# A change to a kernel

A Trainium2 kernel in Tile. Each change is traced through the code before it is run; then its result is given, and at the end why.

## The inputs

From the reference program:

~~~python
D_MODEL = 1024
BATCH = 1
SEQ = 256
DEPTH = 1
HEAD_DIM = 64
A_Q_HEADS = 8
A_KV_HEADS = 2
A_GROUP = A_Q_HEADS // A_KV_HEADS
B_HEADS = 4
B_V_DIM = 2 * HEAD_DIM
A_Q = A_Q_HEADS * HEAD_DIM
A_KV = A_KV_HEADS * HEAD_DIM
B_QK = B_HEADS * 2 * HEAD_DIM
B_V = B_HEADS * B_V_DIM
MIX_WIDTH = A_Q + B_V
IN_WIDTH = A_Q + 2 * A_KV + 2 * B_QK + B_V
D_FF = 4 * D_MODEL
GRID_W = 64
ROPE_THETA = 10000.0
REL_BUCKETS = 32
REL_MAX_DIST = 128
Q_BLOCK = 128
EPS = 1e-6
D_FF_2 = 2816
MLSTM_HEADS = 4
MLSTM_DQK = 128
MLSTM_DV = 256
MLSTM_CHUNK = 64
CONV_WIDTH = 4
FOX_HEADS = 16
FOX_DH = 64
FOX_BLOCK = 128
N_MOD = 9
MLSTM_QK = MLSTM_HEADS * MLSTM_DQK
MLSTM_V = MLSTM_HEADS * MLSTM_DV
FOX_W = FOX_HEADS * FOX_DH
MIX_SPLITS = (MLSTM_QK, MLSTM_QK, MLSTM_V, MLSTM_V, MLSTM_HEADS, MLSTM_HEADS, FOX_W, FOX_W, FOX_W, FOX_HEADS, D_MODEL, D_MODEL)
MIX_WIDTH_2 = 2 * MLSTM_QK + 2 * MLSTM_V + 2 * MLSTM_HEADS + 3 * FOX_W + FOX_HEADS + 2 * D_MODEL
def setup_inputs(seed=0):
    out = dict(first_inputs(seed))
    for name, value in second_inputs(seed + 1).items():
        if name != "x":
            out[name + "_2"] = value
    return out
def setup_inputs(seed=0):
    import zlib
    import numpy as np
    out = dict(_drawn_inputs(seed))
    spreads = {}
    factors = {'a_q_norm_g': 8.0,
     'a_k_norm_g': 8.0,
     'lambda_k1': 187.904,
     'lambda_q2': 7.536,
     'lambda_k2': 8.0,
     'b_ada_2': 6.011,
     'ffn1_norm_g_2': 8.0,
     'mix_norm_g_2': 8.0,
     'conv_w_2': 19.656,
     'conv_b_2': 200.0,
     'mlstm_norm_g_2': 55.491,
     'fox_q_norm_g_2': 8.0,
     'fox_k_norm_g_2': 8.0,
     'ffn2_norm_g_2': 8.0,
     'lambda_q1': 64.0}
    for name, (base, spread) in spreads.items():
        noise = np.random.default_rng([zlib.crc32(name.encode()), seed]).standard_normal(out[name].shape)
        drawn = base * np.exp(spread * noise) if base else spread * noise
        out[name] = __import__('jax').numpy.asarray(drawn.astype(out[name].dtype))
    for name, factor in factors.items():
        out[name] = (out[name] * factor).astype(out[name].dtype)
    return out
~~~

## The kernel

This version passes the check below. Parts that the changes do not touch are left out, as marked.

~~~python
import math
from collections import deque
from contextlib import ExitStack
import numpy as np
import concourse.bass as bass
import concourse.tile as tile
from concourse import bass_isa, mybir
from concourse._compat import with_exitstack
F32 = mybir.dt.float32
F32R = mybir.dt.float32r
BF16 = mybir.dt.bfloat16
AF = mybir.ActivationFunctionType
# ... lines 13 to 17 left out
P = 128
D = 1024
S = 256
FF2 = 2816
LAM0 = 0.8 - 0.6 * math.exp(0.0)
def constants():
# ... lines 24 to 32 left out
    onehot = np.zeros((32, 512), np.float32)
    onehot[bucket, np.arange(512)] = 1.0
    i = np.arange(P)
    ident = np.eye(P, dtype=np.float32)
# ... lines 37 to 42 left out
    packed = np.concatenate([mask_q, np.ascontiguousarray(mask_q.T), sel], axis=1)
    rope = np.concatenate([rope_c[:P], rope_c[P:], rope_s[:P], rope_s[P:]], axis=1)
    return {"ident": ident, "packed": np.ascontiguousarray(packed), "rope": np.ascontiguousarray(rope), "onehot": onehot}
def layout(a):
# ... lines 47 to 54 left out
    rows.append(np.concatenate([b, zero(b, P - N_GATE)], axis=-1))
    row = [a[n] for n in ("a_q_norm_g", "a_k_norm_g", "lambda_q1", "lambda_k1", "lambda_q2", "lambda_k2")]
    return {
        "rows": np.concatenate(rows, axis=0),
        "row": np.concatenate(row, axis=1),
        "gate_w": np.ascontiguousarray(apart(a["w_mix_2"])[0]),
# ... lines 61 to 63 left out
N_GATE = 68
C_MQ, C_MT, C_SEL, C_WIDTH = 0, 128, 256, 288
C_RC, C_RS = 0, 128
class Stream:
# ... lines 68 to 71 left out
        self.raw = {}
        self.out = {}
        self.n_load = self.n_split = 0
        self.live = 0
# ... lines 76 to 81 left out
            r = self.pool.tile([P, 2, 512], F32, tag="raw", name=f"raw{self.n_load}", bufs=self.RAW)
# ... lines 83 to 85 left out
    def split_to(self, i):
        nc = self.nc
        while self.n_split < min(i, len(self.items)):
            j = self.n_split
            w, k, c0, n, use, eng, room = self.items[j]
            if use is None and room is None and self.live == self.HL:
# ... lines 92 to 94 left out
            if use is not None:
                use(r, k, c0, n)
            else:
                if room is None:
                    hi = self.pool.tile([P, 2, 512], F32R, tag="hi", name=f"hi{j}", bufs=self.HL)
                    lo = self.pool.tile([P, 2, 512], F32R, tag="lo", name=f"lo{j}", bufs=self.HL)
                    self.live += 1
                else:
                    hi, lo = room()
                nc.scalar.activation(hi[:, :, :n], r[:, :, :n], AF.Copy)
                getattr(nc, eng).tensor_tensor(lo[:, :, :n], r[:, :, :n], hi[:, :, :n].bitcast(F32), ALU.subtract)
                self.out[j] = (hi, lo)
            self.n_split += 1
        self.load_to(self.n_split + self.RAW)
    def need(self, items):
        self.split_to(items[-1] + 1)
        assert self.n_split > items[-1]
    def done(self, items):
        for i in items:
            del self.out[i]
            if self.items[i][6] is None:
                self.live -= 1
@with_exitstack
def body(ctx: ExitStack, tc: tile.TileContext, a: dict, out: bass.AP):
    nc = tc.nc
    W = {k: v[0] for k, v in a.items() if k in _INS and k != "rel_bias"}
    const = ctx.enter_context(tc.tile_pool(name="const", bufs=1))
    wp = ctx.enter_context(tc.tile_pool(name="wp", bufs=1))
    big = ctx.enter_context(tc.tile_pool(name="big", bufs=10))
    modp = ctx.enter_context(tc.tile_pool(name="modp", bufs=4))
    scr = ctx.enter_context(tc.tile_pool(name="scr", bufs=3))
    sml = ctx.enter_context(tc.tile_pool(name="sml", bufs=4))
    dram = ctx.enter_context(tc.tile_pool(name="dram", bufs=1, space=bass.MemoryType.DRAM))
# ... lines 128 to 134 stand in the diff
        count[0] += 1
# ... lines 136 to 142 stand in the diff
        return scr.tile([P, 512], F32, tag="s512", name=name, bufs=bufs)
    def small(n, name="small"):
        return sml.tile([P, n], F32, tag=f"small{n}", name=name, bufs=6)
    def table(name):
        return tc.keep_in_program_order(nc.scalar.preload_act_table_set(name)).ins
    EXP, SILU, SIGM = "natural_log_exp_and_others", "silu_and_others", "sigmoid_and_others"
    table(EXP)
    x = const.tile([P, 2, D], F32, name="x")
    rows = s512("rows")[:, :P]
    nc.sync.dma_start(rows[:N_ROWS, :], a["rows"])
    ident = const.tile([P, P], F32, name="ident")
    nc.sync.dma_start(ident, a["ident"])
    ones = const.tile([P, P], F32, name="ones")
    nc.gpsimd.memset(ones, 1.0)
    psr = aux()
    for _ in range(7):
        nc.tensor.matmul(psr[:, :P], ones, ones, start=True, stop=True)
    for half in range(2):
        nc.sync.dma_start(x[:, 0, half * 512 : (half + 1) * 512], W["x"][0:P, half * 512 : (half + 1) * 512])
    def bcast(name):
        g = modp.tile([P, D], F32, tag="gB", name=name, bufs=1)
        nc.sync.dma_start(g, W[name].partition_broadcast(P))
        return g
    st = Stream(nc, wp)
    def chunk_items(w, k0, k1, c0, n, pool=(), rooms={}):
        return [st.add(w, k, c0, n, None, "gpsimd" if (k - k0) // 2 in pool else "vector", rooms.get(k)) for k in range(k0, k1, 2)]
    mha = const.tile([P, 16], F32, name="mha")
    nc.vector.memset(mha, -0.5)
    epsc = const.tile([P, 1], F32, name="epsc")
# ... lines 172 to 174 left out
    def rsqn(out_, in_, n, eps=None):
        nc.scalar.activation(out_, in_, AF.Ln, bias=epsc if eps is None else eps)
        nc.scalar.activation(out_, out_, AF.Exp, scale=-0.5)
        q = small(8, "newton")[:, :n]
        nc.vector.scalar_tensor_tensor(q, in_, EPS if eps is None else eps, out_, ALU.add, ALU.mult)
        nc.vector.scalar_tensor_tensor(q, q, -0.5, out_, ALU.mult, ALU.mult)
        nc.vector.scalar_tensor_tensor(out_, q, 1.5, out_, ALU.add, ALU.mult)
    def block(ps, xh, xl, k0, items, t, n, first, last, done=None, c0=0):
# ... lines 183 to 193 left out
        if done is None:
# ... lines 195 to 197 left out
    def operand(name, blocks=8):
        return [bigt([P, 4, 2, S], F32R, name) for _ in range(0, blocks, 4)]
# ... lines 200 to 243 left out
    def halves(dst, ps):
        for b in range(2):
            v = dst[:, b * S : (b + 1) * S]
            nc.scalar.activation(v, ps[b][:, S:], AF.Copy)
            nc.vector.tensor_tensor(v, v, ps[b][:, :S], ALU.add)
    def hl(src, X, k0):
        dh, dl = [X[k0 // 4][:, k0 % 4 : k0 % 4 + 2, i, :] for i in range(2)]
        v = src.rearrange("p (b q) -> p b q", b=2)
        nc.scalar.activation(dh, v, AF.Copy)
        nc.vector.tensor_tensor(dl, v, dh.bitcast(F32), ALU.subtract)
# ... lines 254 to 283 left out
    def fill(n=1):
        for _ in range(n):
            while filler:
                try:
                    next(filler[0])
                    break
                except StopIteration:
                    filler.popleft()
    def drain():
        while filler:
            fill()
    def to_hl(src, X, k0, t, nb=4, g=None):
        ps = aux()
        for b in range(nb):
            nc.tensor.transpose(ps[:, b * P : (b + 1) * P], src[:, b * P : (b + 1) * P], ident)
        v = ps[:, : nb * P].rearrange("p (b q) -> p b q", q=P)
        dh, dl = [X[k0 // 4][:, k0 % 4 : k0 % 4 + nb, i, t * P : (t + 1) * P] for i in range(2)]
        if g is None:
            nc.scalar.activation(dh, v, AF.Copy)
            nc.vector.tensor_tensor(dl, v, dh.bitcast(F32), ALU.subtract)
        else:
            nc.scalar.activation(dh, v, AF.Identity, bias=0.0, scale=g)
            nc.vector.scalar_tensor_tensor(dl, v, g, dh.bitcast(F32), ALU.mult, ALU.subtract)
    ssq = {}
    def sumsq(t, half):
        if half == 0:
            ssq[t] = small(2, "ssq")
        junk = s512("junk")
        nc.scalar.activation(junk, x[:, t, half * 512 : (half + 1) * 512], AF.Square, scale=1.0 / 32.0, accum_out=ssq[t][:, half : half + 1])
    def var_of(t):
        v = small(1, "var")
        nc.vector.tensor_scalar(v, ssq[t][:, 0:1], ssq[t][:, 1:2], EPS, ALU.add, ALU.add)
        return v
    def rstd_of(t):
        v = var_of(t)
        r = small(1, "rstd")
        rsq(r, v, 1)
        return r
    us = {}
    def xgain(t, half, g):
        us[t, half] = s512("u")
        c = slice(half * 512, (half + 1) * 512)
        nc.vector.tensor_tensor(us[t, half], x[:, t, c], g[:, c], ALU.mult)
    def xnorm(t, sh, X):
        r = rstd_of(t)
        for half in range(2):
            nc.vector.scalar_tensor_tensor(us[t, half], us[t, half], r, sh[:, half * 512 : (half + 1) * 512], ALU.mult, ALU.add)
        def pe():
            for half in range(2):
                to_hl(us[t, half], X, 4 * half, t)
        return pe
    def gained(t, half, g, X):
        ps = aux()
        for b in range(4):
            nc.tensor.transpose(ps[:, b * P : (b + 1) * P], x[:, t, (4 * half + b) * P : (4 * half + b + 1) * P], ident)
        dh, dl = [X[half][:, :, i, t * P : (t + 1) * P] for i in range(2)]
        for b in range(4):
# ... lines 341 to 358 stand in the diff
            r[:, :nh].unsqueeze(2).to_broadcast([P, nh, hd]),
            ALU.mult,
        )
    w_in = W["w_in"]
    mod = {}
    accs = {}
    def ada_items(m):
        def use(r, k, c0, n):
            o = c0 - m * D
            if k == 0 and o == 0:
                accs[m] = modp.tile([P, D], F32, tag="mod", name=f"macc{m}")
                nc.gpsimd.memset(accs[m], 0.0)
                nc.sync.dma_start(accs[m][0:1, :], W["b_ada_2"][m * D : (m + 1) * D].unsqueeze(0))
            for j in range(2):
                v = accs[m][:, o : o + n]
                p = s512("p")[:, :n]
                nc.scalar.activation(p, r[:, j, :n], AF.Identity, bias=0.0, scale=sc[:, k + j : k + j + 1])
                nc.gpsimd.tensor_tensor(v, v, p, ALU.add)
            if k == 6 and o + n == D:
                mod[m] = modp.tile([P, D], F32, tag="mod", name=f"mod{m}")
                nc.gpsimd.partition_all_reduce(mod[m], accs[m], P, bass_isa.ReduceOp.add)
                if m % 3 == 1:
                    g = bcast(("ffn1_norm_g_2", "mix_norm_g_2", "ffn2_norm_g_2")[m // 3])
                    nc.vector.scalar_tensor_tensor(mod[m], mod[m], 1.0, g, ALU.add, ALU.mult)
        return [(W["w_ada_2"], k, m * D + o, 512, use) for k in range(0, 8, 2) for o in (0, 512)]
    def add_ada(lst, n):
        for _ in range(n):
            if lst:
                st.add(*lst.pop(0))
    def spread(lst, w):
        t, n = sum(w), len(lst)
        at = iter([n * sum(w[: i + 1]) // t for i in range(len(w))])
# ... lines 391 to 397 stand in the diff
    def room_big():
        r = bigt([P, 2, 2, 512], F32R, "wbig")
        return r[:, 0], r[:, 1]
    def room_ph():
        r = ph.tile([P, 2, 2, 512], F32R, name="wph")
        return r[:, 0], r[:, 1]
    it_wo = []
    for kh, rooms in ((0, [room_big, room_big, room_ph]), (4, [])):
        it_wo.append([])
        for n in range(2):
            own = {k: rooms.pop(0) for k in (kh, kh + 2) if rooms}
            it_wo[-1].append(chunk_items(W["w_out"], kh, kh + 4, n * 512, 512, (), own))
        add_ada(ada, 1)
    def down_items(w, groups, last, nxt, n_rooms):
        its = []
        for k0, k1 in groups:
            its.append((k0, []))
            for n in range(2):
                its[-1][1].append(chunk_items(w, k0, k1, n * 512, 512))
                nxt()
        free = [room_big] * n_rooms
        fin = []
        for n in range(2):
            fin.append(chunk_items(w, *last, n * 512, 512, (), {k: free.pop() for k in range(*last, 2) if free}))
        return its, (last[0], fin)
    def ffn_items(w_i, w_o, nxt):
        its = []
# ... lines 425 to 432 left out
    it_up = []
    nxt = spread(ada, (0, 0, 0, 2, 2, 2, 2, 2, 2, 2, 2, 2, 0, 0))
    for c in range(8):
        it_up.append(chunk_items(W["w_up"], 0, 8, c * 512, 512))
        nxt()
    it_dn = down_items(W["w_down"], ((0, 8), (8, 16), (16, 26)), (26, 32), nxt, 6)
    it_f1i, it_f1o = ffn_items(W["ffn1_w_in_2"], W["ffn1_w_out_2"], spread(ada_items(3) + ada_items(4), (0, 0, 1, 1, 1, 1, 1, 1, 1, 1, 1, 1, 3, 3, 0, 0)))
    nxt = spread(ada_items(5) + ada_items(6) + ada_items(7), (0, 0, 1, 1, 1, 2, 1, 2, 1, 2, 1, 2, 1, 2, 1, 2, 4))
    it_mix = {}
    for nm, c0, cs in (
        ("vm", 1024, 2), ("qm", 0, 1), ("km", 512, 1), ("qf", 3080, 2), ("kf", 4104, 2), ("vf", 5128, 2),
        ("om", 2048, 2), ("gb", 7192, 2), ("ga", 6168, 2),
    ):
        it_mix[nm] = []
        for c in range(cs):
            it_mix[nm].append(chunk_items(W["w_mix_2"], 0, 8, c0 + c * 512, 512, (1, 3)))
            nxt()
    it_bb, it_ba = [], []
    for its, w in ((it_bb, "w_branch_b_2"), (it_ba, "w_branch_a_2")):
        for n in range(2):
            its.append(chunk_items(W[w], 0, 8, n * 512, 512))
            if w[-3] == "b" and n == 1:
                nxt()
    it_wo2, free = [], [room_big] * 2
    for n in range(2):
# ... lines 458 to 463 stand in the diff
    X = operand("X")
    xv = views(X)
    nc.tensor.transpose(psr[:, :N_ROWS], rows[:N_ROWS, :], ident[:N_ROWS, :N_ROWS])
    cols = const.tile([P, N_ROWS], F32, name="cols")
    nc.vector.tensor_copy(cols, psr[:, :N_ROWS])
    for t in range(2):
        for half in range(2):
            gained(t, half, R_GA, X)
        st.split_to(2 * t + 2)
    r1, e1 = const.tile([P, 2], F32, name="r1"), const.tile([P, 2], F32, name="e1")
    for t in range(2):
        for half in range(2):
            sumsq(t, half)
# ... lines 477 to 482 stand in the diff
    gbq, fqg, gbk = gq8[:, 0:1], gq8[:, 1:9], cols[:, R_BK : R_BK + 1]
    gsub = const.tile([P, 1], F32, name="gsub")
    nc.vector.tensor_scalar(gsub, cols[:, R_SUB : R_SUB + 1], 1.0 - LAM0, None, ALU.mult)
    def col(r, i):
        return cols[:, r + i : r + i + 1]
    row = s512("row")[:, :N_ROW]
    nc.sync.dma_start(row, a["row"][0].partition_broadcast(P))
    rope_t = s512("rope_t")[:, :256]
    nc.sync.dma_start(rope_t, a["rope"])
    gq = row[:, O_AQ:O_LAM].rearrange("p (w d) -> p w d", w=2)
    rc = ph.tile([P, 2, 2, 64], F32, name="rc")
    rs = ph.tile([P, 2, 2, 64], F32, name="rs")
# ... lines 495 to 501 stand in the diff
            for dst, o, g in ((rc, C_RC, gq), (rs, C_RS, gsw)):
                nc.vector.scalar_tensor_tensor(
                    dst[:, t, w, :], rope_t[:, o + t * 64 : o + (t + 1) * 64], f, g[:, w, :], ALU.mult, ALU.mult
                )
    nlam = const.tile([P, 1], F32, name="nlam")
    lt = ph.tile([P, 2, 64], F32, name="lt")
    ls = const.tile([P, 2], F32, name="ls")
    lv = row[:, O_LAM:N_ROW].rearrange("p (a b d) -> p a b d", a=2, b=2)
    nc.vector.tensor_tensor(lt, lv[:, :, 0, :], lv[:, :, 1, :], ALU.mult)
    nc.vector.tensor_reduce(ls, lt, AX, ALU.add)
    nc.scalar.activation(ls, ls, AF.Exp)
    nc.vector.tensor_scalar(nlam, ls[:, 1:2], ls[:, 0:1], LAM0, ALU.subtract, ALU.subtract)
    va = ph.tile([P, 2, P], F32, name="va")
    kaT = ph.tile([P, S], F32, name="kaT")
    def rope(nrm, t, w, nh, dst):
        n = nh * 64
        m1, m2 = s512("m1"), s512("m2")
        c = rc[:, t, w, :].unsqueeze(1).to_broadcast([P, nh, 64])
        nc.vector.tensor_tensor(m1[:, :n].rearrange("p (h d) -> p h d", d=64), nrm, c, ALU.mult)
        nv = nrm.rearrange("p h (a b c) -> p h a b c", a=2, b=2)
        mv = m2[:, :n].rearrange("p (h a b c) -> p h a b c", a=2, b=2, c=16)
        sv = rs[:, t, w, :].rearrange("p (a b c) -> p a b c", a=2, b=2)
        for b in range(2):
            s_ = sv[:, :, b, :].unsqueeze(1).to_broadcast([P, nh, 2, 16])
            nc.vector.tensor_tensor(mv[:, :, :, b, :], nv[:, :, :, 1 - b, :], s_, ALU.mult)
        g = dst.shape[1]
        nc.vector.tensor_tensor(
            dst, m1[:, :n].rearrange("p (g j d) -> p g j d", g=g, d=64), m2[:, :n].rearrange("p (g j d) -> p g j d", g=g, d=64), ALU.add
        )
    def ev_kava(t, ps):
        nc.scalar.activation(va[:, t, :], ps[:, 128:256], AF.Identity, bias=0.0, scale=r1[:, t : t + 1])
        kn, kr = s512("kn"), s512("kr")
        head_norm(ps[:, :128], 2, 64, kn[:, :128], eps=e1[:, t : t + 1])
        rope(kn[:, :128].rearrange("p (h d) -> p h d", d=64), t, 1, 2, kr[:, :128].rearrange("p (g j d) -> p g j d", g=1, d=64))
        def pe():
            p2 = aux()
            nc.tensor.transpose(p2[:, :P], kr[:, :P], ident)
# ... lines 539 to 551 stand in the diff
                nc.tensor.transpose(p2[:, b * P : (b + 1) * P], qr[:, b * P : (b + 1) * P], ident)
            nc.scalar.activation(qaT[:, :, t * P : (t + 1) * P], p2.rearrange("p (b q) -> p b q", q=P), AF.Copy)
        later.append(pe)
    kbT = bigt([P, 4, S], F32, "kbT")
    qbT = bigt([P, 4, S], F32, "qbT")
    vb = bigt([P, 2, 512], F32, "vb")
    def ev_b(dst, g):
        def f(t, ps):
            kn = s512("kn")
            head_norm(ps, 8, 64, kn, eps=e1[:, t : t + 1])
            def pe():
                p2 = acc()
                for b in range(4):
                    nc.tensor.transpose(p2[:, b * P : (b + 1) * P], kn[:, b * P : (b + 1) * P], ident)
                nc.scalar.activation(
                    dst[:, :, t * P : (t + 1) * P], p2.rearrange("p (b q) -> p b q", q=P), AF.Identity, bias=0.0, scale=g
                )
            later.append(pe)
        return f
    def ev_vb(t, ps):
        nc.scalar.activation(vb[:, t, :], ps, AF.Identity, bias=0.0, scale=r1[:, t : t + 1])
    MX = operand("MX")
    mv = views(MX)
    def pipelined(units, stages):
        n, m = len(units), len(stages)
        for i in range(n + m - 1):
            for s in range(m):
                u = i - s
                if 0 <= u < n:
                    stages[s](units[u])
            fill()
    def gqa():
        pv, rec, ex, exT = {}, {}, {}, {}
        def scores(u):
            qt, jp, g = u
            if jp == g == 0:
                rec[qt] = small(8, "rec")
            ps = aux()
            for i in range(2):
                nc.tensor.matmul(
                    ps[:, i * S : (i + 1) * S], qaT[g * 64 : (g + 1) * 64, 2 * jp + i, qt * P : (qt + 1) * P],
                    kaT[g * 64 : (g + 1) * 64, :], start=True, stop=True,
# ... lines 594 to 603 stand in the diff
            e = ex.pop(u)
            p2 = aux()
            for b in range(4):
                nc.tensor.transpose(p2[:, b * P : (b + 1) * P], e[:, b * P : (b + 1) * P], ident)
            eT = s512("eT")
            nc.scalar.activation(eT, p2, AF.Copy)
            exT[u] = eT
        def pvs(u):
            qt, jp, g = u
            if jp == g == 0:
                pv[qt] = acc()
            eT = exT.pop(u)
            for i in range(2):
                h = 4 * g + 2 * jp + i
                for kt in range(2):
                    nc.tensor.matmul(
                        pv[qt][:, h * 64 : (h + 1) * 64], eT[:, (2 * i + kt) * P : (2 * i + kt + 1) * P], va[:, kt, g * 64 : (g + 1) * 64],
                        start=kt == 0, stop=kt == 1,
                    )
            if jp == g == 1:
                oa = s512("oa")
                nc.vector.tensor_tensor(
                    oa.rearrange("p (h d) -> p h d", d=64), pv[qt].rearrange("p (h d) -> p h d", d=64),
                    rec[qt].unsqueeze(2).to_broadcast([P, 8, 64]), ALU.mult,
                )
                fill()
                to_hl(oa, MX, 0, qt)
        return scores, trans, pvs
    def diff():
# ... lines 633 to 638 stand in the diff
            nm, sm, rr = small(4, "nm"), small(4, "sm"), small(4, "rr")
            for c in range(2):
                ps = aux()
                for i in range(2):
                    h = 2 * hp + i
                    nc.tensor.matmul(
                        ps[:, i * S : (i + 1) * S], qbT[c * 64 : (c + 1) * 64, h, qt * P : (qt + 1) * P],
                        kbT[c * 64 : (c + 1) * 64, h, :], start=True, stop=True,
                    )
                s.append(s512("s"))
                nc.vector.tensor_tensor(
                    s[c].rearrange("p (h k) -> p h k", h=2), ps.rearrange("p (h k) -> p h k", h=2),
                    bias[:, 2 * hp : 2 * hp + 2, qt, :], ALU.add,
                )
                nc.vector.tensor_reduce(nm[:, 2 * c : 2 * c + 2], s[c].rearrange("p (h k) -> p h k", h=2), AX, ALU.max, negate=True)
                for i in range(2):
                    z = 2 * c + i
                    nc.scalar.activation(
                        s[c][:, i * S : (i + 1) * S], s[c][:, i * S : (i + 1) * S], AF.Exp, bias=nm[:, z : z + 1], accum_out=sm[:, z : z + 1]
                    )
            nc.vector.reciprocal(rr[:, 2:4], sm[:, 2:4])
            nc.vector.scalar_tensor_tensor(rr[:, 0:2], rr[:, 2:4], nlam, sm[:, 0:2], ALU.mult, ALU.mult)
            for i in range(2):
                v = slice(i * S, (i + 1) * S)
                nc.vector.scalar_tensor_tensor(s[0][:, v], s[1][:, v], rr[:, i : i + 1], s[0][:, v], ALU.mult, ALU.add)
            nc.vector.scalar_tensor_tensor(rec[qt][:, 2 * hp : 2 * hp + 2], sm[:, 0:2], EPS, sm[:, 0:2], ALU.mult, ALU.mult)
            at[u] = s[0]
        def trans(u):
            att = at.pop(u)
            p2 = aux()
            for b in range(4):
                nc.tensor.transpose(p2[:, b * P : (b + 1) * P], att[:, b * P : (b + 1) * P], ident)
            aT = s512("aT")
            nc.scalar.activation(aT, p2, AF.Copy)
            atT[u] = aT
        def pvs(u):
            qt, hp = u
            if hp == 0:
                pv[qt] = bank("flex", 1)
            aT = atT.pop(u)
            for i in range(2):
                h = 2 * hp + i
                for kt in range(2):
                    nc.tensor.matmul(
                        pv[qt][:, h * P : (h + 1) * P], aT[:, (2 * i + kt) * P : (2 * i + kt + 1) * P], vb[:, kt, h * P : (h + 1) * P],
                        start=kt == 0, stop=kt == 1,
                    )
            if hp == 1:
                ob = s512("ob")
                head_norm(pv[qt], 4, P, ob, each=rec[qt])
                fill()
                to_hl(ob, MX, 4, qt, g=gsub)
# ... lines 691 to 731 stand in the diff
    nc.vector.tensor_scalar(sc, sc, 1.0, None, ALU.add)
    nc.vector.reciprocal(sc, sc)
    nc.vector.tensor_tensor(sc, sc, c8, ALU.mult)
    ready = set()
    def named(nm, xv):
        yield from chunk(xv, it_c[nm], 512, evs[nm])
        ready.add(nm)
    for nm in ("kb", "qb", "vb"):
        filler.append(named(nm, xv))
    def have(*nms):
        if not ready.issuperset(nms):
            while not ready.issuperset(nms):
                fill()
            flush()
    wo_ps = {}
    def wout_q(t, kh):
        for n in range(2):
            if kh == 0:
                wo_ps[n, t] = acc()
            st.need(it_wo[kh][n])
            block(wo_ps[n, t], *mv, 4 * kh, it_wo[kh][n], t, 512, kh == 0, kh == 1)
            if kh == 1:
                ev_wo(n, t, wo_ps[n, t])
            yield
    r2 = const.tile([P, 2], F32, name="r2")
    def ev_res(n, t, ps):
        c = slice(n * 512, (n + 1) * 512)
        nc.vector.tensor_tensor(x[:, t, c], ps, x[:, t, c], ALU.add)
        sumsq(t, n)
    X = operand("X")
    def ev_wo(n, t, ps):
        ev_res(n, t, ps)
        gained(t, n, R_GM, X)
        if n == 1:
            nc.vector.reciprocal(r2[:, t : t + 1], var_of(t))
    gqa_stages, gqa_units = gqa(), [(qt, jp, g) for qt in range(2) for jp in range(2) for g in range(2)]
    diff_stages, diff_units = diff(), [(qt, hp) for qt in range(2) for hp in range(2)]
    units = [(gqa_stages, u, (), 0) for u in gqa_units] + [(diff_stages, u, ("kb", "qb"), 1) for u in diff_units]
    def step(i, stages, u, needs, kh):
        if i == 0:
            have(*needs)
        if i == 2 and kh == 1:
            have("vb")
# ... lines 775 to 781 stand in the diff
            if 0 <= i - j < len(units):
                step(j, *units[i - j])
        fill()
    drain()
    flush()
    phase.close()
    in_phase1[0] = False
    xv = views(X)
    U = operand("U", 32)
    Xu = X
    def ev_up(c):
        def f(t, ps):
            r = s512("r")
            nc.scalar.activation(r, ps, AF.Relu)
            nc.scalar.activation(r, r, AF.Square)
            later.append(lambda: to_hl(r, U, 4 * c, t))
        return f
    def ev_upx(c):
        def f(h, ps):
            r = s512("r")
            halves(r, ps)
            if c < 7:
                nc.scalar.activation(r, r, AF.Relu)
                nc.vector.tensor_tensor(r, r, r, ALU.mult)
            else:
                nc.vector.scalar_tensor_tensor(r, r, 0.0, r, ALU.max, ALU.mult)
# ... lines 808 to 813 stand in the diff
        pss = {}
        for g, (k0, items) in enumerate(its):
            for n in range(2):
                st.need(items[n])
                for t in range(2):
                    if g == 0:
                        pss[n, t] = acc()
                    block(pss[n, t], *uv, k0, items[n], t, 512, g == 0, fine and n == t == 1 and g == len(its) - 1)
                    if g == n == 0:
                        flush()
                    if t == 0:
                        st.split_to(items[n][-1] + 5)
        k0, items = last
        st.need(items[0] + items[1])
        for t in range(2):
            for n in range(2):
                if fine and n == t == 1:
                    evac(n, t, pss[n, t], store=False)
                    for c0 in (0, S):
                        ps = aux()
                        block(ps, *uv, k0, items[n], t, c0 + S, True, True, c0 == S, c0)
                        evac(n, t, ps, c0, c0 + S)
                    continue
                if n == t == 1:
                    norm(0)
                block(pss[n, t], *uv, k0, items[n], t, 512, False, True)
# ... lines 840 to 851 left out
    def ev_gated(m, f, last):
        def ev(n, t, ps, c0=0, c1=512, store=True):
            c = slice(n * 512 + c0, n * 512 + c1)
            d = s512("d")[:, c0:c1]
# ... lines 856 to 870 left out
    def ffn_(its_in, its_out, xv, m, last):
# ... lines 872 to 874 left out
        def ev_a(n):
            def f(t, ps):
                s_[t] = s512("silu")
# ... lines 878 to 885 left out
        def ev_ax(h, ps):
            s_[h] = s512("silu")
            halves(s_[h], ps)
            nc.scalar.activation(s_[h], s_[h], AF.Silu)
        def ev_bx(c):
            def f(h, ps):
                u = s512("u")
# ... lines 893 to 908 left out
    ph = ctx.enter_context(tc.tile_pool(name="phase2", bufs=1))
    g_ml = ph.tile([P, D], F32, name="g_ml")
    nc.sync.dma_start(g_ml, W["mlstm_norm_g_2"].rearrange("h d -> (h d)").partition_broadcast(P))
    ones_s = ph.tile([N_GATE, S], F32, name="ones_s")
# ... lines 913 to 915 left out
    def biased(c0, n=512):
        b = ph.tile([P, 512], F32, tag="bb", name="bb", bufs=2)
        nc.sync.dma_start(b[:, :n], b_mix[c0 : c0 + n].partition_broadcast(P))
        return b
    vm = bigt([P, 2, 4, 257], F32, "vm")
# ... lines 921 to 929 left out
    gps = aux()[:N_GATE]
    for k in range(8):
        x2 = X[k // 4][:, k % 4]
        def both():
            nc.tensor.matmul(gps, gateh[:, k], x2.rearrange("p a q -> p (a q)"), start=k == 0, stop=k == 7)
        if k < 7:
            both()
        nc.tensor.matmul(gps[:, :S], gatel[:, k], x2[:, 0, :], start=False, stop=False)
        if k == 7:
            both()
    gt, gl, gf, gm = [s512(n)[:N_GATE] for n in ("gt", "gl", "gf", "gm")]
    nc.scalar.activation(gt[:, :S], gps[:, S:], AF.Identity, bias=cols[:N_GATE, R_GB : R_GB + 1], scale=1.0)
# ... lines 942 to 944 left out
    tc.keep_in_program_order(nc.scalar.activation(gl[:, :S], gl[:, :S], AF.Exp))
    tc.keep_in_program_order(nc.scalar.activation(gl[:, :S], gl[:, :S], AF.Ln, bias=ones[:N_GATE, 0:1]))
    silu_set = table(SILU)
    nc.vector.scalar_tensor_tensor(gl[:, :S], gt[:, :S], 0.0, gl[:, :S], ALU.min, ALU.subtract)
    FA = ph.tile([P, 2, 2, 4], F32, name="FA")
    eM = FA[:, :, 1, :]
    FMP = ph.tile([96, 2, 384], BF16, name="FMP")
# ... lines 952 to 956 left out
    nc.vector.tensor_tensor(gf[i4, :S], gt[i4, :S], gm[i4, S:], ALU.subtract)
# ... lines 958 to 960 left out
    def gates_pe():
        ps = aux()
        for t in range(2):
            nc.tensor.transpose(ps[:, t * 96 : t * 96 + N_GATE], gf[:, t * P : (t + 1) * P], ident[:N_GATE, :N_GATE])
        v = ps[:, :192].rearrange("p (t g c) -> p t g c", t=2, g=3)
        nc.vector.tensor_copy(FA, v[:, :, 1:3, 0:4])
    def gate_parts():
        v = lambda w: w[0:16, :].rearrange("p (a q) -> p a q", a=2)
        src = v(gf)
        res = v(s512("r16"))
        b = ph.tile([16, 2, S], BF16, name="b16")
        nc.vector.tensor_copy(FMP[0:16, :, :S], src)
        nc.vector.tensor_tensor(res, src, FMP[0:16, :, :S], ALU.subtract)
        nc.vector.tensor_copy(b, res)
        nc.vector.tensor_copy(FMP[32:48, :, :S], b)
        nc.vector.tensor_tensor(res, res, b, ALU.subtract)
# ... lines 977 to 980 left out
    qkm = bigt([P, 8, S], F32, "qkm")
    def conv(blk, ps):
        z, y = s512("z"), s512("y")
        nc.gpsimd.memset(z[:, 0:3], 0.0)
        nc.scalar.activation(z[:, 3:259], ps[:, :S], AF.Identity, bias=col(R_MIX, blk), scale=1.0)
# ... lines 986 to 1014 left out
    nc.scalar.activation(eM, eM, AF.Exp, scale=-1.0)
    def ev_plain(dst, c, c0):
        b = biased(c0 + c * 512)
        def f(t, ps):
            nc.vector.tensor_tensor(dst[:, t, c * 512 : (c + 1) * 512], ps, b, ALU.add)
        return f
    qfT, kfT, vf = bigt([P, 8, S], F32, "qfT"), bigt([P, 8, S], F32, "kfT"), bigt([P, 2, D], F32, "vf")
    def ev_f(dst, c, c0, gain):
        b = biased(c0 + c * 512)
        def f(t, ps):
            z = s512("z")
            nc.vector.tensor_tensor(z, ps, b, ALU.add)
            head_norm(z, 8, 64, z)
            def pe():
                p2 = aux()
                for i in range(4):
                    nc.tensor.transpose(p2[:, i * P : (i + 1) * P], z[:, i * P : (i + 1) * P], ident)
                nc.vector.tensor_tensor(
                    dst[:, 4 * c : 4 * c + 4, t * P : (t + 1) * P], p2.rearrange("p (b q) -> p b q", q=P),
                    gain[:, 4 * c : 4 * c + 4].unsqueeze(2).to_broadcast([P, 4, P]), ALU.mult,
# ... lines 1035 to 1043 left out
    hA = bigt([P, 2, 4, S], F32, "hA")
    den = ph.tile([P, 2, 4], F32, name="den")
    hms = ph.tile([P, 2, 4], F32, name="hms")
    def mlstm():
        sd, sts = {}, {}
        def scores(h):
            pk, pd = aux(), aux()
# ... lines 1051 to 1053 left out
            sn = selb[:, 16 + h : 17 + h].to_broadcast([96, P])
            nc.tensor.matmul(pd[:, 0:384], sn, AP, start=True, stop=False)
            nc.tensor.matmul(pd[:, 0:P], identb, maskt, start=False, stop=False)
            nc.tensor.matmul(pd[:, S:384], identb, maskt, start=False, stop=True)
            dt = s512("dt")
            nc.scalar.activation(dt[:, 0:S], pd[:, 0:S], AF.Exp, bias=FA[:, 0, 0, h : h + 1])
            nc.scalar.activation(dt[:, S : S + P], pd[:, S : S + P], AF.Exp, bias=FA[:, 1, 0, h : h + 1])
            nc.vector.scalar_tensor_tensor(dt[:, : S + P], pk[:, : S + P], P ** -0.5, dt[:, : S + P], ALU.mult, ALU.mult)
            sts[h] = dt
        def nums(h):
            dt = sts.pop(h)
            for t in range(2):
                ps = aux()
# ... lines 1067 to 1072 left out
                junk = s512("junk")
                nc.scalar.activation(junk[:, :S], ps[:, :S], AF.Square, scale=1.0 / 16.0, accum_out=hms[:, t, h : h + 1])
# ... lines 1075 to 1077 left out
    fill()
    mlstm()
    co = ph.tile([P, 2, 4], F32, name="co")
    ct = ph.tile([P, 2, 4], F32, name="ct")
# ... lines 1082 to 1086 left out
    cr = ph.tile([P, 2, 4], F32, name="cr")
# ... lines 1088 to 1091 left out
    om = bigt([P, 2, D], F32, "om")
    gb = bigt([P, 2, D], F32, "gb")
    ga = bigt([P, 2, D], F32, "ga")
# ... lines 1095 to 1097 left out
    yb = bigt([P, 2, D], F32, "yb")
    def fox():
        ex, exT, pv, rec = {}, {}, {}, {}
        def scores(h):
            b, g = divmod(h, 2)
            hs = slice(g * 64, (g + 1) * 64)
            if h % 4 == 0:
                rec[h // 4] = small(8, "rec")
            ps = aux()
            sp = selb[:, h : h + 1]
            sn = selb[:, 16 + h : 17 + h].to_broadcast([96, P])
            nc.tensor.matmul(ps[:, 0:384], sn, FP, start=True, stop=False)
            nc.tensor.matmul(ps[:, 0:S], FP[:, P:S], sp.to_broadcast([96, S]), start=False, stop=False)
            nc.tensor.matmul(ps[:, S:384], FP[:, 0:P], sp.to_broadcast([96, P]), start=False, stop=False)
            nc.tensor.matmul(ps[:, P:384], identb, maskq, start=False, stop=False)
            nc.tensor.matmul(ps[:, 0:S], qfT[hs, b, P:S], kfT[hs, b, :], start=False, stop=False)
            nc.tensor.matmul(ps[:, S:384], qfT[hs, b, 0:P], kfT[hs, b, 0:P], start=False, stop=True)
            nm, sm = small(2, "nm"), small(2, "sm")
            e = s512("e")
            for t, v in ((0, slice(S, 384)), (1, slice(0, S))):
                nc.vector.tensor_reduce(nm[:, t : t + 1], ps[:, v], AX, ALU.max, negate=True)
                nc.scalar.activation(e[:, v], ps[:, v], AF.Exp, bias=nm[:, t : t + 1], accum_out=sm[:, t : t + 1])
            nc.vector.reciprocal(rec[h // 4].rearrange("p (t h) -> p t h", t=2)[:, :, h % 4], sm)
            ex[h] = e
        def trans(h):
            e = ex.pop(h)
            p2 = aux()
            for i in range(3):
                nc.tensor.transpose(p2[:, i * P : (i + 1) * P], e[:, i * P : (i + 1) * P], ident)
            eT = s512("eT")
            nc.vector.tensor_copy(eT[:, :384], p2[:, :384])
            exT[h] = eT
        def pvs(h):
            if h % 4 == 0:
                pv[h // 4] = aux()
# ... lines 1133 to 1138 left out
            if h % 4 == 3:
                u = h // 4
                for t in range(2):
                    nc.vector.tensor_tensor(
                        yb[:, t, u * S : (u + 1) * S].rearrange("p (h d) -> p h d", d=64), o[:, t, :, :],
                        rec[u][:, 4 * t : 4 * t + 4].unsqueeze(2).to_broadcast([P, 4, 64]), ALU.mult,
# ... lines 1145 to 1148 left out
    for t in range(2):
        for half in range(2):
            to_hl(yb[:, t, half * 512 : (half + 1) * 512], ybX, 4 * half, t)
            fill()
# ... lines 1153 to 1165 left out
    mg = bigt([P, 2, D], F32, "mg")
# ... lines 1167 to 1185 left out
    def ev_ba(c):
        v = slice(c * 512, (c + 1) * 512)
        def f(t, ps):
            d = s512("d")
# ... lines 1190 to 1211 left out
_INS = [
    "x", "attn_norm_g", "w_in", "a_q_norm_g", "a_k_norm_g", "b_q_norm_g", "b_k_norm_g", "lambda_q1", "lambda_k1",
    "lambda_q2", "lambda_k2", "b_subln_g", "rel_bias", "w_out", "mlp_norm_g", "w_up", "w_down", "c_2", "w_ada_2",
# ... lines 1215 to 1233 left out
~~~

## The check

Each version is built for the chip and then run in the instruction-level simulator with its race detector on. The run must end, and the outputs must be finite and agree with the reference within bounds. A version can fail by a data race, a semaphore race, a deadlock, NaN or inf, wrong values, a read of memory that it has not written, or a refusal by the build. The simulator fills memory that was never written with NaN and refuses most reads of bytes that still belong to an earlier tile. Tile gives a tile its slot at its first write; tiles of one tag take their slots in the order in which the code first writes them, while other ready work may be reordered; a deadlock over slots is found when the kernel is built. The race detector takes semaphore waits and drains, with what follows from them, as order. Queue order serves between TensorE's matmuls and transposes, except in the row-tile case below; on another engine it does not order a compute instruction's write after an earlier compute instruction's read, whatever the distance. It also counts as data races, when nothing orders them, two engines on one PSUM bank and 32-partition quadrant, reads included; two matmuls from different row tiles of one tiling mode into one bank and quadrant; and two Pool instructions in which different Q7 cores both read or both write the same 16 partitions, the cores being counted from each operand's start partition. A wait on an engine's compute instruction covers its earlier compute instructions. Most reads of SBUF or PSUM bytes last written under another tensor's name are refused, padding included.

## Change 1, to the kernel above

~~~diff
--- before.py
+++ after.py
@@ -128,7 +128,7 @@
     phase = ExitStack()
     ph = phase.enter_context(tc.tile_pool(name="phase1", bufs=1))
     psum = ctx.enter_context(tc.tile_pool(name="psum", bufs=1, space=PSUM))
-    count, in_phase1 = [0, 0], [True]
+    count, in_phase1, flex_free = [0, 0], [True], [True]
     def bank(tag, bufs, dt=F32):
         return psum.tile([P, 512], dt, tag=tag, name=tag, bufs=bufs)
     def acc():
@@ -136,7 +136,7 @@
         return bank("flex", 1) if not in_phase1[0] and count[0] % 4 == 0 else bank("acc", 3)
     def aux(dt=F32):
         count[1] += 1
-        return bank("flex", 1, dt) if in_phase1[0] and count[1] % 5 == 0 else bank("aux", 4, dt)
+        return bank("flex", 1, dt) if flex_free[0] and count[1] % 5 == 0 else bank("aux", 4, dt)
     def bigt(shape, dt=F32, name="big"):
         return big.tile(shape, dt, tag="big", name=name)
     def s512(name="s512", bufs=7):
@@ -341,18 +341,21 @@
             v, gain = ps[:, b * P : (b + 1) * P], cols[:, g + 4 * half + b : g + 4 * half + b + 1]
             nc.scalar.activation(dh[:, b], v, AF.Identity, bias=0.0, scale=gain)
             nc.vector.scalar_tensor_tensor(dl[:, b], v, gain, dh[:, b].bitcast(F32), ALU.mult, ALU.subtract)
-    def head_norm(src, nh, hd, dst, eps=None, each=None):
+    def head_norm(src, nh, hd, dst, eps=None, each=None, r=None):
         n = nh * hd
         sq = s512("sq")
         nc.scalar.activation(sq[:, :n], src, AF.Square, scale=1.0 / math.sqrt(hd))
         m = small(8, "ms")
         nc.vector.tensor_reduce(m[:, :nh], sq[:, :n].rearrange("p (h d) -> p h d", d=hd), AX, ALU.add)
-        r = small(8, "rs")
+        if r is None:
+            r = small(8, "rs")
         if each is not None:
             nc.vector.tensor_tensor(m[:, :nh], m[:, :nh], each[:, :nh], ALU.add)
             rsq(r[:, :nh], m[:, :nh], nh)
         else:
             rsqn(r[:, :nh], m[:, :nh], nh, eps)
+        if dst is None:
+            return
         nc.vector.tensor_tensor(
             dst.rearrange("p (h d) -> p h d", d=hd),
             src.rearrange("p (h d) -> p h d", d=hd),
@@ -391,7 +394,7 @@
         return lambda: add_ada(lst, next(at) - (n - len(lst)))
     ada = ada_items(0) + ada_items(1) + ada_items(2)
     cdef = {
-        "kava": (512, 256, (1,)), "qa": (0, 512, (0, 1)), "kb": (1280, 512, ()), "qb": (768, 512, (0, 1, 2, 3)),
+        "kava": (512, 256, ()), "qa": (0, 512, ()), "kb": (1280, 512, ()), "qb": (768, 512, (0, 1, 2, 3)),
         "vb": (1792, 512, (1, 2, 3)),
     }
     it_c = {nm: chunk_items(w_in, 0, 8, *v) for nm, v in cdef.items()}
@@ -458,6 +461,10 @@
         it_wo2.append(chunk_items(W["w_out_2"], 0, 8, n * 512, 512, (), {k: free.pop() for k in range(0, 8, 2) if free}))
     it_f2i, it_f2o = ffn_items(W["ffn2_w_in_2"], W["ffn2_w_out_2"], spread(ada_items(8), (0, 0, 1, 1, 1, 1, 1, 1, 1, 1, 0, 0, 0, 0, 0, 0)))
     st.load_to(2)
+    rb = const.tile([32, 4], F32, name="rb")
+    nc.sync.dma_start(rb, a["rel_bias"])
+    oh = s512("oh")[:32]
+    nc.sync.dma_start(oh, a["onehot"])
     nc.sync.dma_start(x[:, 1, :], W["x"][P:S, :])
     st.load_to(4)
     norms = {}
@@ -477,6 +484,19 @@
         v = var_of(t)
         rsq(r1[:, t : t + 1], v, 1)
         nc.vector.tensor_scalar(e1[:, t : t + 1], v, EPS, None, ALU.mult)
+    bias = bigt([P, 4, 2, S], F32, "bias")
+    for h in range(4):
+        psb = aux()
+        nc.tensor.matmul(psb, rb[:, h : h + 1].to_broadcast([32, P]), oh, start=True, stop=True)
+        v = bias[:, h].rearrange("p t k -> p (t k)")
+        if h % 2:
+            nc.vector.tensor_copy(v, psb)
+        else:
+            nc.scalar.activation(v, psb, AF.Copy)
+    pitch = 512
+    toep = dram.tile([4, P * (pitch + 1)], F32, name="toep")
+    nc.sync.dma_start(toep.rearrange("h (p j) -> p h j", j=pitch + 1)[:, :, :512], bias.rearrange("p h t k -> p h (t k)"))
+    tr = toep[:, : P * pitch].rearrange("h (p j) -> p h j", j=pitch)
     gq8 = const.tile([P, 9], F32, name="gq8")
     nc.vector.tensor_scalar(gq8[:, 0:1], cols[:, R_BQ : R_BQ + 1], 0.125, None, ALU.mult)
     nc.vector.tensor_scalar(gq8[:, 1:9], cols[:, R_FQ : R_FQ + 8], 0.125, None, ALU.mult)
@@ -495,7 +515,7 @@
     gsw = ph.tile([P, 2, 64], F32, name="gsw")
     gv, gw = gq.rearrange("p w (a b c) -> p w a b c", a=2, b=2), gsw.rearrange("p w (a b c) -> p w a b c", a=2, b=2)
     for b in range(2):
-        nc.gpsimd.tensor_copy(gw[:, :, :, b, :], gv[:, :, :, 1 - b, :])
+        nc.vector.tensor_copy(gw[:, :, :, b, :], gv[:, :, :, 1 - b, :])
     for t in range(2):
         for w in range(2):
             f = 0.125 if w == 0 else 1.0
@@ -539,13 +559,14 @@
             nc.scalar.activation(kaT[:, t * P : (t + 1) * P], p2[:, :P], AF.Copy)
         later.append(pe)
     qaT = bigt([P, 4, S], F32, "qaT")
+    rq = ph.tile([P, 2, 8], F32, name="rq")
     def ev_qa(t, ps):
-        qn, qr = s512("qn"), s512("qr")
-        head_norm(ps, 8, 64, qn, eps=e1[:, t : t + 1])
+        qr = s512("qr")
         rope(
-            qn.rearrange("p (h d) -> p h d", d=64), t, 0, 8,
+            ps.rearrange("p (h d) -> p h d", d=64), t, 0, 8,
             qr.rearrange("p (j g d) -> p g j d", g=2, d=64),
         )
+        head_norm(ps, 8, 64, None, eps=e1[:, t : t + 1], r=rq[:, t, :])
         def pe():
             p2 = aux()
             for b in range(4):
@@ -594,10 +615,14 @@
                 )
             nm, sm = small(2, "nm"), small(2, "sm")
             nc.vector.tensor_reduce(nm, ps.rearrange("p (g k) -> p g k", g=2), AX, ALU.max, negate=True)
+            h = 4 * g + 2 * jp
+            nc.vector.tensor_tensor(nm, nm, rq[:, qt, h : h + 2], ALU.mult)
             e = s512("e")
             for i in range(2):
-                nc.scalar.activation(e[:, i * S : (i + 1) * S], ps[:, i * S : (i + 1) * S], AF.Exp, bias=nm[:, i : i + 1], accum_out=sm[:, i : i + 1])
-            h = 4 * g + 2 * jp
+                nc.scalar.activation(
+                    e[:, i * S : (i + 1) * S], ps[:, i * S : (i + 1) * S], AF.Exp, bias=nm[:, i : i + 1],
+                    scale=rq[:, qt, h + i : h + i + 1], accum_out=sm[:, i : i + 1],
+                )
             nc.vector.reciprocal(rec[qt][:, h : h + 2], sm)
             ex[u] = e
         def trans(u):
@@ -633,6 +658,7 @@
         pv, at, atT, rec = {}, {}, {}, {}
         def scores(u):
             qt, hp = u
+            flex_free[0] = False
             if hp == 0:
                 rec[qt] = small(8, "recb")
             s = []
@@ -691,41 +717,9 @@
         return scores, trans, pvs
     evs = {"kb": ev_b(kbT, gbk), "qb": ev_b(qbT, gbq), "vb": ev_vb}
     opening(xv, it_c["kava"], 256, ev_kava, it_c["qa"], 512, ev_qa)
-    rb = const.tile([32, 4], F32, name="rb")
-    nc.sync.dma_start(rb, a["rel_bias"])
-    psb = aux()
-    bias = bigt([P, 4, 2, S], F32, "bias")
-    oh = bias[:32, 0].rearrange("p t k -> p (t k)")
-    trow = bias[:4, 1].rearrange("p t k -> p (t k)")
-    nc.sync.dma_start(oh, a["onehot"])
-    nc.tensor.matmul(psb[:4, :512], rb, oh, start=True, stop=True)
-    nc.vector.tensor_copy(trow, psb[:4, :512])
-    pitch = 512
-    toep = dram.tile([4, P * (pitch + 1)], F32, name="toep")
-    tw = toep.rearrange("h (p j) -> h p j", j=pitch + 1)
-    nc.sync.dma_start(tw[:, :, :512], trow.unsqueeze(1).to_broadcast([4, P, 512]))
-    tr = toep[:, : P * pitch].rearrange("h (p j) -> p h j", j=pitch)
     for qt in range(2):
         o = 255 - P * qt
         nc.sync.dma_start(bias[:, :, qt, :], tr[:, :, o : o + S])
-    packed = s512("packed")[:, :C_WIDTH]
-    nc.sync.dma_start(packed, a["packed"])
-    gateh = const.tile([P, 8, N_GATE], F32R, name="gateh")
-    gatel = const.tile([P, 8, N_GATE], F32R, name="gatel")
-    for k in (0, 4):
-        gater = s512("gater")[:, : 4 * N_GATE].rearrange("p (k c) -> p k c", k=4)
-        nc.sync.dma_start(gater, a["gate_w"][k * P : (k + 4) * P].rearrange("(k p) c -> p k c", p=P))
-        nc.scalar.activation(gateh[:, k : k + 4], gater, AF.Copy)
-        nc.vector.tensor_tensor(gatel[:, k : k + 4], gater, gateh[:, k : k + 4].bitcast(F32), ALU.subtract)
-    identb = const.tile([P, P], BF16, name="identb")
-    maskq = const.tile([P, 2 * P], BF16, name="maskq")
-    maskt = const.tile([P, P], BF16, name="maskt")
-    selb = const.tile([96, 32], BF16, name="selb")
-    nc.gpsimd.tensor_copy(identb, ident)
-    for i in range(2):
-        nc.gpsimd.tensor_copy(maskq[:, i * P : (i + 1) * P], packed[:, C_MQ : C_MQ + P])
-    nc.gpsimd.tensor_copy(maskt, packed[:, C_MT : C_MT + P])
-    nc.gpsimd.tensor_copy(selb, packed[:96, C_SEL : C_SEL + 32])
     sc = const.tile([P, 8], F32, name="sc")
     c8 = cols[:, R_C : R_C + 8]
     nc.scalar.activation(sc, c8, AF.Exp, scale=-1.0)
@@ -775,7 +769,7 @@
         stages[i](u)
         if i == 2 and all(u[1:]):
             filler.append(wout_q(u[0], kh))
-    fill()
+    fill(2)
     flush()
     for i in range(len(units) + 2):
         for j in range(3):
@@ -808,6 +802,24 @@
             hl(r, U, 4 * c + 2 * h)
         return f
     opening(xv, it_up[0], 512, ev_up(0), it_up[1], 512, ev_up(1))
+    packed = s512("packed")[:, :C_WIDTH]
+    nc.sync.dma_start(packed, a["packed"])
+    gateh = const.tile([P, 8, N_GATE], F32R, name="gateh")
+    gatel = const.tile([P, 8, N_GATE], F32R, name="gatel")
+    for k in (0, 4):
+        gater = s512("gater")[:, : 4 * N_GATE].rearrange("p (k c) -> p k c", k=4)
+        nc.sync.dma_start(gater, a["gate_w"][k * P : (k + 4) * P].rearrange("(k p) c -> p k c", p=P))
+        nc.scalar.activation(gateh[:, k : k + 4], gater, AF.Copy)
+        nc.vector.tensor_tensor(gatel[:, k : k + 4], gater, gateh[:, k : k + 4].bitcast(F32), ALU.subtract)
+    identb = const.tile([P, P], BF16, name="identb")
+    maskq = const.tile([P, 2 * P], BF16, name="maskq")
+    maskt = const.tile([P, P], BF16, name="maskt")
+    selb = const.tile([96, 32], BF16, name="selb")
+    nc.scalar.activation(identb, ident, AF.Copy)
+    for i in range(2):
+        nc.scalar.activation(maskq[:, i * P : (i + 1) * P], packed[:, C_MQ : C_MQ + P], AF.Copy)
+    nc.scalar.activation(maskt, packed[:, C_MT : C_MT + P], AF.Copy)
+    nc.scalar.activation(selb, packed[:96, C_SEL : C_SEL + 32], AF.Copy)
     for c in range(2, 8):
         run(across(Xu, it_up[c], 512, ev_upx(c)))
     def down(its, last, uv, evac, fine=False):
~~~

### Trace

1. The hunks, in order.
- New flag `flex_free`. `aux()` tests it in place of `in_phase1` (PSUM tag `flex`, 1 slot).
- `head_norm` takes `r` and returns early on `dst is None`.
- `kava` and `qa` splits move from GpSimd to VectorE.
- `rb` and `oh` (an `s512` tile, 32 partitions) are loaded early.
- `bias` (tag `big`) is filled early by four broadcast matmuls and written to DRAM `toep`.
- The `gsw` copy moves to VectorE.
- `rq` [P,2,8] is new in `phase1`. `ev_qa` ropes raw `ps`, and the norm factor goes to `rq`.
- gqa `scores` applies `rq` in the Exp.
- diff `scores` clears `flex_free`.
- The old bias block is removed and the readback into `bias` stays.
- `fill()` becomes `fill(2)`.
- The `packed`, `gateh`, `identb`, mask and `selb` setup moves behind the up `opening`, with ScalarE copies.

2. Bias matmuls. The `lhsT` is `rb[:, h:h+1].to_broadcast([32, P])`, so K=32 and M=128. The `rhs` is `oh` [32,512]. The output is [128,512] fp32, one bank, with `start=True, stop=True`. Both operands are fp32 in SBUF from partition 0. Only the free dimension has step 0, so dim 0 still supplies the partitions. Every partition p gets `sum_k rb[k,h]*onehot[k,j]`, which is the old `trow[h,j]`. Each `psb` is its own tile with a single reader: ScalarE for h=0,2 and VectorE for h=1,3. No bank sees two readers.

3. Toeplitz addresses. The write puts element (p,h,j) at `h*128*513 + p*513 + j` for j<512. The read takes `p*512 + o + k`, which equals `p*513 + (o+k-p)`.
- qt=0, o=255: the column runs from 255-127=128 to 510.
- qt=1, o=127: the column runs from 0 to 382.

All columns lie in 0..511, so the unwritten column 512 is never read. `bias[:, h]` viewed as `p (t k)` is 512 wide, and all four h are written before the DMA out. The readback overwrites `bias` after the DMA that reads it. It reads `toep`, a pool tile, so Tile's tracking makes it wait for that write to complete, which covers the WAR hazard too.

4. Does `oh` starve the `s512` ring of 7? The first writes in code order are `rows`, `oh`, four `junk` tiles, `row` and `rope_t`, eight in all. `rows` is released after `nc.tensor.transpose(psr[:, :N_ROWS], ...)`, each `junk` has no reader, and `oh` is released after the h=3 matmul, which precedes `row` in the code. The peak held is far below 7.

5. Does the earlier `bias` overfill `big` (10 slots)? At its first write only the two `X` tiles are live. Later the order is `qaT`, `kbT`, then `qbT`, the first `MX` tile, `wbig` and `vb`. `bias` was already written before `kbT` and is still released after the last diff `scores`. Only its place against `qaT` swaps, so the peak count is the same.

6. The `flex` bank. Before the change, `pv[qt] = bank("flex", 1)` shared the slot with every fifth `aux()` throughout phase 1. Now, from the first diff `scores`, `aux()` always returns tag `aux`. The question is whether any `aux` tile is held long enough to block a ring of 4.
- gqa's `pv` is `acc()` and diff's is `flex`.
- The `ps` and `p2` tiles are each consumed within the stage that allocates them.
- An aux-drawn `flex` tile taken before unit 8 is read out before diff `pvs` starts two steps later.
- After phase 1 `flex_free` stays False, as `in_phase1` did.

The bank total stays 3+4+1=8. The count shifts by three, because four calls replace one. `psr` is call 1, and `gained` makes calls 2 to 5. The fifth takes `flex` and is consumed at once. The bias calls are 6 to 9, all on tag `aux`.

7. `ev_qa` arithmetic. Rope is linear in its input within a head: `m1 = nrm*c`, `m2 = swap(nrm)*s`. The old `qn` was `ps*r` with one r per (token, head), so the new `qr` is the old one divided by r. Scores have query tokens on the partitions, matching `rq[:, qt, :]`.

On the head index, `dst` is `qr` viewed as `p (j g d) -> p g j d`, and `m1` is viewed as `(g j d)` with g=2, so source head = 4g+j. Block j of `qaT` holds partitions `g*64..`. `scores` uses j=2jp+i, so the head is `4g+2jp+i = h+i`. For unit (0,0,0) the columns are 0,1; for (0,1,0) they are 2,3; for (1,1,1) they are 6,7. Since r>0, `max(r*s) = r*max(s)`, and `nm*r` is the correct negated maximum. The exponent `r*s - r*max` is at most a rounding above 0, so it cannot overflow.

8. `ev_qa` operands and banks. In `rope`, each `ALU.mult` `tensor_tensor` takes one PSUM input (`nrm` or `nv`) and one SBUF input, and the final `ALU.add` reads only the SBUF tiles `m1` and `m2`. The Trainium skill, "PSUM — Partial Sum Buffer", allows VectorE at most one tensor input from PSUM, and that holds here. The views have three free dims after `b` is indexed. VectorE's reads and the ScalarE `Square` hit the same bank, which that page counts as a collision even for two reads. They belong to one tile `ps`, and Tile serializes two engines on one bank within a tensor.

`rsqn` gets `r[:, :8]`, a [P,8] view, and writes it by Ln, Exp and the last `scalar_tensor_tensor`. Both t are written inside `opening`, before any `scores`. The last read of `rq` precedes `phase.close()`. Its cost is 64 bytes per partition, and the pool total cannot be formed from the printed lines. `s512` use drops by one tile, since `qn` is gone. The bodies of `opening`, `chunk` and `flush` are left out.

9. `fill(2)`. This advances the `kb` generator one more yield before `flush()`. `have("kb","qb")` and `have("vb")` still gate the readers on `ready`. Could the extra step hold more `acc()` tiles when gqa's `pv[0] = acc()` arrives at i=2? Each later point sees the filler one yield ahead. `wout_q(0, 0)` is appended at the tail at i=5 (unit (0,1,1)) and holds two `acc` tiles until kh=1. The yields of `chunk` are not printed, so the exact slot order is not countable. The queue order kb, qb, vb, wout is unchanged, and `wout_q` starts only when `vb` is exhausted.

10. Moved setup. The printed readers of `gateh`, `gatel`, `identb`, `maskq`, `maskt` and `selb` are `gps`, `mlstm` and `fox`, all later in the code than the new place. `packed` and the two `gater` tiles are `s512` tiles read at once. The concern is the ring: `ev_up`'s `r` tiles wait in `later`, at most four (two c by two t). Four plus three is 7, which fits even if none of them frees first. ScalarE Copy from fp32 SBUF to bf16 SBUF is legal, and `selb` covers partitions 0..95. The Trainium skill, "ScalarE: Activation LUTs", puts copy in every table set, so no set changes. The removed GpSimd copies carried only Tile's own waits, which Tile regenerates for the new engine.

11. Engine swaps. The `gsw` copy reads `row` and writes a different tile, three free dims, on VectorE. The `lo` subtraction for `kava` and `qa` has both inputs in SBUF from partition 0, so they share a start quadrant.

12. Weighing. No certain fault appears. The riskiest new access is VectorE's reading of `ps` by `rope` in `ev_qa`, shared with ScalarE's `Square` in `head_norm(ps, 8, 64, None, ..., r=rq[:, t, :])`, closed by both reading the one tile. Next comes a slot deadlock from `fill(2)` on `acc`, which is possible but not shown by the printed lines. The forecast is a pass.

Verdict before the run: it passes the check (chance of passing: 77 in 100).

### Result

The version passed the check. It also gave the right result on a Trainium2 chip.

## Why change 1 passed

A near version deadlocked:

~~~text
DeadlockException: Deadlock detected!
Tile mix_norm_g_2_4527 (needed by I-4528, InstDMACopy from kernel.py::164) is waiting for a slot of tag 'gB' of pool 'modp' (bufs=1); all of that tag's slots are held by ffn1_norm_g_2_2452.
Tile raw33_1415 (needed by I-1416, InstDMACopy from kernel.py::83) is waiting for a slot of tag 'raw' of pool 'wp' (bufs=4); all of that tag's slots are held by raw24_873, raw29_1228, raw31_1281, raw32_1287.
Tile hi31_1423 (needed by I-1425, InstActivation from kernel.py::104) is waiting for a slot of tag 'hi' of pool 'wp' (bufs=6); all of that tag's slots are held by hi23_885, hi25_1224, hi26_1230, hi27_1277, hi28_1283, hi30_1417.
[cut]
~~~

From that version to this one:

~~~diff
--- before.py
+++ after.py
@@ -129,5 +129,5 @@
     ph = phase.enter_context(tc.tile_pool(name="phase1", bufs=1))
     psum = ctx.enter_context(tc.tile_pool(name="psum", bufs=1, space=PSUM))
-    count, in_phase1 = [0, 0], [True]
+    count, in_phase1, flex_free = [0, 0], [True], [True]
     def bank(tag, bufs, dt=F32):
         return psum.tile([P, 512], dt, tag=tag, name=tag, bufs=bufs)
@@ -137,5 +137,5 @@
     def aux(dt=F32):
         count[1] += 1
-        return bank("flex", 1, dt) if in_phase1[0] and count[1] % 5 == 0 else bank("aux", 4, dt)
+        return bank("flex", 1, dt) if flex_free[0] and count[1] % 5 == 0 else bank("aux", 4, dt)
     def bigt(shape, dt=F32, name="big"):
         return big.tile(shape, dt, tag="big", name=name)
@@ -659,4 +659,5 @@
         def scores(u):
             qt, hp = u
+            flex_free[0] = False
             if hp == 0:
                 rec[qt] = small(8, "recb")
~~~

The weakest place is the PSUM tag `flex`, which has one slot. In diff `pvs`, `pv[qt] = bank("flex", 1)` takes it at `hp == 0` and holds it until `head_norm(pv[qt], 4, P, ob, each=rec[qt])` in the `hp == 1` step. Between these, `scores`, `trans` and the fillers call `aux()`. With the test on `in_phase1[0]`, every fifth call also asks for `flex`. If one lands in that window, its TensorE write needs the slot, which frees only after the later `head_norm` has read `pv[qt]`. For a call in `scores` or `trans`, the order of the `s512` tag closes the cycle: the `s` or `aT` tile fed by that call must be first written before `head_norm`'s `sq`. The rule comes from the code and the check (slot at first write, one tag in code order), not from a skill page.

The old kernel had the same test and passed, likely protected only by the value of `count[1]`. Four early `psb = aux()` calls replacing one move that value; the printed lines do not show whether `fill(2)` moves it too. `flex_free[0] = False` in diff `scores` runs two loop steps before the first diff `pvs`, so no `aux()` returns `flex` afterwards.

The near version lacks only that flag and deadlocked. The printed message names waits on `gB`, `raw` and `hi`, then is cut. These are likely downstream: the held `hi` tiles wait for matmuls behind the blockage, and `raw31` and `raw32` wait for `hi` slots. By the item order `raw24` and `raw29` are `ada` items, whose `use` takes an `s512` tile and no `hi`. Which call fell in the window is not printed. The chip run separately confirms the result.

The trace in hindsight. Step 6 decided it: after the first diff `scores`, `aux()` returns tag `aux` only, so `pv[qt]` alone holds `flex`. It never said that the shifted count makes the flag necessary, and step 12 ranked `ps` in `ev_qa` as the riskiest place instead. Steps that rested on left-out lines include 4 and 5 (write order through `opening`), 6 (call numbers, and how long `opening` and `chunk` hold banks), 8 (both t of `rq` written inside `opening`), 9 (yields of `chunk`) and 10 (at most four `r` tiles; `to_hl` in `later`). The pass settles the `acc` doubt over `fill(2)`, the `s512` and `big` rings, the space for `rq` and the step-0 `lhsT`.

To carry over. When a counter picks a one-slot PSUM tag every nth call and another tile holds that tag across pipeline steps, any change that adds, moves or removes calls shifts the count. Check whether a call can now land while the holder is live, or whether a flag shuts the tag off first.
